# A change to a kernel

A Trainium2 kernel in raw Bass. Each change is traced through the code before it is run; then its result is given, and at the end why.

## The inputs

From the reference program:

~~~python
D_MODEL = 1024
BATCH = 1
SEQ = 256
DEPTH = 2
GRID_W = 64
CTX_LEN = 256
HEAD_DIM = 64
BLOCK = 128
WINDOW = 128
ROPE_BASE = 10000.0
NORM_EPS = 1e-6
NEG_INF = -1e30
N_BRANCH = 4
BRANCH_WIDTH = 256
RW_HEADS = 4
RW_WIDTH = RW_HEADS * HEAD_DIM
RW_DECAY_LORA = 64
RW_AAA_LORA = 64
RW_MV_LORA = 32
RW_GATE_LORA = 128
RW_GN_EPS = 64e-5
SW_HEADS = 4
SW_KV_HEADS = 2
MLA_HEADS = 4
MLA_NOPE = 64
MLA_ROPE = 32
MLA_V = 64
MLA_Q_RANK = 256
MLA_KV_RANK = 128
GA_HEADS = 4
GA_KV_HEADS = 2
D_FF = 3584
N_EXPERTS = 8
TOP_K = 2
D_FF_EXPERT = 3584
MOE_BLOCK = 128
IN_WIDTHS = (4 * RW_WIDTH,
             SW_HEADS * HEAD_DIM, SW_KV_HEADS * HEAD_DIM, SW_KV_HEADS * HEAD_DIM,
             MLA_Q_RANK, MLA_KV_RANK, MLA_ROPE,
             GA_HEADS * HEAD_DIM, GA_KV_HEADS * HEAD_DIM, GA_KV_HEADS * HEAD_DIM,
             N_BRANCH * D_MODEL)
kernel_name = 'hybrid_flow_backbone'
~~~

The reference program's inputs, by name, type and shape:

~~~text
x: float32 [1, 256, 1024]
c: float32 [1, 1024]
ctx: float32 [1, 256, 1024]
c_ctx: float32 [1024]
w_mod: float32 [2, 1024, 6144]
b_mod: float32 [2, 6144]
norm1: float32 [2, 1024]
norm2: float32 [2, 1024]
w_in: float32 [2, 1024, 6560]
w_branch: float32 [2, 4, 256, 1024]
w_out: float32 [2, 1024, 1024]
rw_mu: float32 [2, 2, 1024]
rw_w0: float32 [2, 2, 256]
rw_w1: float32 [2, 2, 256, 64]
rw_w2: float32 [2, 2, 64, 256]
rw_a0: float32 [2, 2, 256]
rw_a1: float32 [2, 2, 256, 64]
rw_a2: float32 [2, 2, 64, 256]
rw_v0: float32 [1, 256]
rw_v1: float32 [1, 256, 32]
rw_v2: float32 [1, 32, 256]
rw_g1: float32 [2, 256, 128]
rw_g2: float32 [2, 128, 256]
rw_k_k: float32 [2, 256]
rw_k_a: float32 [2, 256]
rw_r_k: float32 [2, 256]
rw_ln_w: float32 [2, 256]
rw_ln_b: float32 [2, 256]
sw_sink: float32 [2, 4]
mla_q_norm: float32 [2, 256]
mla_w_uq: float32 [2, 256, 384]
mla_kv_norm: float32 [2, 128]
mla_w_ukv: float32 [2, 128, 512]
ga_q_norm: float32 [2, 64]
ga_k_norm: float32 [2, 64]
ffn_w1: float32 [1, 1024, 3584]
ffn_w3: float32 [1, 1024, 3584]
ffn_w2: float32 [1, 3584, 1024]
moe_router: float32 [1, 1024, 8]
moe_w1: float32 [1, 8, 1024, 3584]
moe_w3: float32 [1, 8, 1024, 3584]
moe_w2: float32 [1, 8, 3584, 1024]
final_norm: float32 [1024]
~~~

## The kernel

This version passes the check below. Parts that the changes do not touch are left out, as marked.

~~~python
import numpy as np
import concourse.bass as bass
from concourse import mybir
from contextlib import ExitStack
P = 128
D = 1024
KD = D // P
CTX = 256
LAT = 256
TOK = CTX + LAT
DEPTH = 2
UW = 2048
# ... lines 13 to 21 left out
FT = FF // P
# ... lines 23 to 27 left out
MOD_UNITS = 6 * D // UC
# ... lines 29 to 58 left out
PROJ_UNITS, MERGE_UNITS, OUT_UNITS = 10, 20, 4
# ... lines 60 to 62 left out
EARLY_MODS = 2 * D // UC
EARLY_ORDER = [m for pair in range(EARLY_MODS // 2) for m in (pair, EARLY_MODS // 2 + pair)]
ATTENTION_MODS = ([(0, m) for m in range(EARLY_MODS, MOD_UNITS)] + [(1, m) for m in range(EARLY_MODS)],
                  [(1, m) for m in range(EARLY_MODS, MOD_UNITS)])
ATTENTION_IN = [EARLY_MODS + PROJ_UNITS]
ATTENTION_IN.append(ATTENTION_IN[0] + len(ATTENTION_MODS[0]) + MERGE_UNITS + OUT_UNITS + FFN_IN_UNITS + FFN_OUT_UNITS
                    + PROJ_UNITS)
MOD_AT = {(0, m): n for n, m in enumerate(EARLY_ORDER)}
for _at, _mods in zip(ATTENTION_IN, ATTENTION_MODS):
    MOD_AT.update({lm: _at + n for n, lm in enumerate(_mods)})
LAYER_UNITS = tuple([at - PROJ_UNITS + u for u in range(PROJ_UNITS)] + [at + len(mods) + u for u in range(rest)]
                    for at, mods, rest in zip(ATTENTION_IN, ATTENTION_MODS,
# ... lines 75 to 80 left out
ATT_AT, GATE_AT = 8, 2 * PROJ_UNITS
OUT_AT = GATE_AT + 2 * MERGE_UNITS
# ... lines 83 to 110 left out
        rows, cols = key
# ... lines 112 to 125 left out
def backbone(nc, wstream, small, vecs, consts, router, xin, out, known):
# ... lines 127 to 129 left out
    with ctx:
# ... lines 131 to 134 left out
        ring = sb("ring", [P, RING, UW])
# ... lines 136 to 164 left out
        bank = [ctx.enter_context(nc.psum_tensor(f"bank{i}", [P, TOK], F32)) for i in range(8)]
        unit_loaded = [sem(f"unit_loaded{i}") for i in range(RING)]
        moe_loaded = [sem(f"moe_loaded{i}") for i in range(MOE_RING)]
        unit_used = sem("unit_used")
# ... lines 169 to 176 left out
        def done(*step):
            name, value = book.known.get(step, ("products", 1))
            return by_name[name], value
# ... lines 180 to 185 left out
        def S(name, at=0, n=128):
# ... lines 187 to 194 left out
            return hats_of[d][:, 4 + q, :]
        def kh(d, q):
            return hats_of[d][:, 6 + q, :]
        def X(d, i, j):
            if d == 0:
                return T(i + j)
            at = SPARE[i] + j
            return ring[:, at // 4, at % 4 * TOK:(at % 4 + 1) * TOK]
        vt = T(VT_, 2).rearrange("p a b -> p (a b)").rearrange("p (c f) -> p c f", c=NCH)
        def whole(i):
            return T(i).rearrange("p (h t) -> p h t", h=4)
        def blocks(i):
            return T(i).rearrange("p (k h t) -> p k h t", k=2, h=4)
        DD, D2, FW = blocks(M_), blocks(M_ + 1), blocks(M_ + 2)
        FG_of = (blocks(FG_), blocks(FG_ + 1))
        EC, D8 = blocks(E0_), blocks(D8_)[:, 0]
        E1_of = (whole(E1_), whole(E1_ + 1))
        AR2_of = ((whole(AR2_), whole(AR2_ + 1)), (whole(AR2_ + 2), whole(AR2_ + 3)))
        def ends(d):
            return (rows(0), rows(1)) if d == 0 else (rows(1), rows(0))
        bk_of = (T(BK_), T(BK_ + 1))
        ORDER = {0: (0, 1, 2, 3), 1: (1, 0, 3, 2)}
        groups = [(d, c) for d in range(2) for c in ORDER[d]]
        def q_blocks(l):
            lat = [(CTX, TOK), (CTX + P, TOK)]
            return lat if l == DEPTH - 1 else lat + [(0, CTX), (P, CTX)]
# ... lines 221 to 231 stand in the diff
        norm_jobs = [("mla_q", [CQ, CQ + 1], 256), ("mla_kv", [CKV], 128), ("ga_q", [GAQ], HD), ("ga_q", [GAQ + 1], HD),
                     ("ga_k", [GAK], HD)]
        norm_bank = (6, 7, 4, 5, 6)
        def lo(l):
            return 0 if l < DEPTH - 1 else CTX
        def key_only(l, name):
            return 0 if name in ("swk", "gak", "kpe", "ga_k", "mla_kv") else lo(l)
        def acc_tokens(t):
            return Shifted(acc[:, t, :])
        def attention_products(l):
            q, a = slice(lo(l), TOK), slice(0, TOK)
            return [(CQ, P, q), (CQ + 1, P, q), (CKV, P, a), (KPE, 96, a), (GAQ, P, q), (GAQ + 1, P, q),
                    (GAK, P, a), (SWK, P, a), (SWQ, P, q), (SWQ + 1, P, q)]
        router_w = sb("router_w", [P, KD, EXPERTS])
        logit, pick1, pick2 = sb("logit", [P, 2, 8]), sb("pick1", [P, 2, 8]), sb("pick2", [P, 2, 8])
        picked = sb("picked", [P, 2, 8])
        scan8, gate8, rank8 = sb("scan8", [P, 2, 8]), sb("gate8", [P, 2, 8]), sb("rank8", [P, 2, 8])
        top = sb("top", [P, 2, 2])
        topd = sb("topd", [P, 2])
        over = sb("over", [P, 3, 8])
        over_f = sb("over_f", [P, 5])
        over_i = sb("over_i", [P, 5], I32)
        pass_rank, pass_gate = sb("pass_rank", [P, 2, PASSES + 1]), sb("pass_gate", [P, 2, PASSES + 1])
        ftm = T(0, 4).rearrange("p a b -> p (a b)").rearrange("p (t d) -> p t d", t=2)
        acc = T(4, 4).rearrange("p a b -> p (a b)").rearrange("p (k t) -> p k t", k=KD)
# ... lines 257 to 261 left out
        ring_low = part("weights_low", [P, RING, UW], ring_at)
# ... lines 263 to 266 left out
        h_low = part("h_low", [P, KD, TOK], hT_at)
        h_parts = {"rwkv": (split_tiles("h_high_rwkv", 28), split_tiles("h_low_rwkv", 36)),
                   "attention": (split_tiles("h_high_attention", 28), split_tiles("h_low_attention", 36)),
                   "gates": (split_tiles("h_high_gates", 8), h_low),
                   "ffn": (split_tiles("h_high_ffn", 30), h_low)}
# ... lines 272 to 305 left out
        def _(sp):
# ... lines 307 to 311 left out
            scratch = {units[0] + u: l for l, units in enumerate(LAYER_UNITS) for u in (5, 6, 7)}
# ... lines 313 to 330 left out
            def load(first, j, q):
                s = q % MOE_RING
                sp.wait_ge(moe_used, j * MOE_UNITS + ((EXPERTS + 1) * MOE_UNITS + q - MOE_RING + 1))
                sp.dma_start(moe_slot(s)[0], wstream[first + q]).then_inc(moe_loaded[s], 16)
# ... lines 335 to 337 left out
            first = first_unit(0)
            for q in range(AHEAD):
                load(first, 0, q)
            with sp.If(again > 0):
                with sp.Fori(0, again) as j:
                    first = first_unit(j)
                    for q in range(AHEAD, MOE_UNITS):
                        load(first, j, q)
                    first = first_unit(j + 1)
                    for q in range(AHEAD):
                        load(first, j + 1, q)
# ... lines 349 to 353 left out
        def _(pe):
            def mm(o, lhsT, rhs, first=True, last=True):
                return nc.tensor.matmul(o, lhsT, rhs, start=first, stop=last)
            def three(o, left, right, first, last):
                mm(o, left[0], right[0], first, False)
                mm(o, left[0], right[1], False, False)
                return mm(o, left[1], right[0], False, last)
            half = [0]
            def next_half():
                j = half[0]
                half[0] += 1
                u, cols = half_at(j)
                pe.wait_ge(*done("weights low", j))
                return j, wh[:, j % 4, :], ring_low[:, u % RING, cols]
            def half_done(ins, j, *step):
                u, _ = half_at(j)
                ins.then_inc(*tick(unit_used if j % 2 else products, *step))
                book.same(step, ("used", j))
            def project(o, w, stage, l, cols, width=P):
                high, low = h_parts[stage]
                for k in range(KD):
                    pe.wait_ge(*done("h low", stage, l, k))
                    left = (w[0][:, k * P:k * P + width], w[1][:, k * P:k * P + width])
                    ins = three(o, left, (high[:, k, cols], low[:, k, cols]), k == 0, k == KD - 1)
                return ins
            def mod_row(l, m, b):
                u = MOD_AT[l, m]
                pe.wait_ge(unit_loaded[u % RING], 16 * (u // RING + 1))
                w = ring[:, u % RING, :]
                for k in range(KD):
                    g = k % 4
                    ins = mm(bank[b][32 * g:32 * g + 32, 0:UC], csil[:, k, :], w[:, k * UC:(k + 1) * UC],
                             k < 4, k >= 4)
                ins.then_inc(*tick(unit_used, "mod row product", l, m))
            def mod_turn(l, m, half, b):
                pe.wait_ge(*done("mod row", l, m))
                for c in range(2):
                    at = (half * 2 + c) * P
                    ins = mm(bank[b][:, UC + 2 * c:UC + 2 * c + 2], T(ROWS)[:, at:at + P], C("sel", 2))
                ins.then_inc(*tick(products, "mod product", l, m))
            def first_modulation():
                pe.wait_ge(*done("csil rest"))
                for n in range(EARLY_MODS + 1):
                    if n < EARLY_MODS:
                        if n >= 2:
                            pe.wait_ge(*done("mod row", 0, EARLY_ORDER[n - 2]))
                        mod_row(0, EARLY_ORDER[n], n % 2)
                    if n >= 1:
                        if n >= 3:
                            pe.wait_ge(*done("mod", 0, EARLY_ORDER[n - 3]))
                        mod_turn(0, EARLY_ORDER[n - 1], (n - 1) % 2, 3 - n % 2)
# ... lines 405 to 412 left out
            def rwkv_in(l):
                for i, t in enumerate(IN_ORDER):
                    j, *w = next_half()
                    if i >= 4:
                        pe.wait_ge(*done("f0", l, IN_ORDER[i - 4]))
                    half_done(project(bank[i % 4][:], w, "rwkv", l, slice(0, TOK)), j, "f product", l, t)
# ... lines 419 to 428 left out
            def inner(l):
# ... lines 430 to 433 left out
                for n, name in enumerate(("w1", "a1", "g1") + (("v1",) if l else ())):
# ... lines 435 to 438 left out
            def direction(l, d):
                half_rows = slice(HD * d, HD * d + HD)
                for j in range(2):
                    if d == 0:
                        pe.wait_ge(*done("inner", l, "a1" if j else "w1"))
                    else:
                        pe.wait_ge(*(done("v gate", l, j) if l else done("kk root", l, j)))
# ... lines 446 to 520 left out
            def carry_across(l, m):
                first, second = ends(groups[m][0])
                pe.wait_ge(*done("W", l, m))
                for p in range(2):
                    pe.wait_ge(*done("u", l, m, p))
                    for q in range(2):
                        ins = mm(bank[6 + p][second, P + q * HD:P + (q + 1) * HD], FW[first, 1, 2 * p + q, :],
                                 uu[first, p, q, :])
# ... lines 529 to 546 left out
            def carry_y(l, m):
                d, c = groups[m]
                if c * CH >= lo(l):
# ... lines 550 to 565 left out
            def gram_blocks(l, n):
                d, c = groups[n]
                first, second = ends(d)
# ... lines 569 to 585 left out
                for q in range(2):
                    for p in range(2):
                        ins = mm(bank[2 + p][second, (4 + q) * HD:(5 + q) * HD], ar_of[d][rows(p), q, c, 0, second],
                                 bh(d, q)[rows(p), of_chunk(first)])
# ... lines 590 to 594 left out
            def across_second(l, n):
                first, second = ends(groups[n][0])
                pe.wait_ge(*done("G2", l, n))
                pe.wait_ge(*done("FC", l, n))
                across(bank[3], first, FW[:, 0], FG_of[n % 2][:, 1], second).then_inc(*tick(products, "W product", l, n))
            def solve(l, n):
                d, c = groups[n]
                first, second = ends(d)
# ... lines 603 to 675 left out
            def attention_in(l):
                outs, own_cols, lat = attention_products(l), slice(lo(l), TOK), slice(CTX, TOK)
                def product(n):
                    j, *w = next_half()
# ... lines 680 to 682 left out
                    half_done(project(bank[n % 4][:, cols], w, "attention", l, cols), j, "attention product", l, n)
# ... lines 684 to 721 left out
                def rotate(n):
# ... lines 723 to 725 left out
                    elif name in ("gaq", "gak"):
# ... lines 727 to 738 left out
                def values(b):
                    if b == 0:
                        both.extend(next_half() for _ in range(2))
# ... lines 742 to 745 left out
                    for k in range(KD):
# ... lines 747 to 749 left out
                        if b == 3 and k == 3:
                            half_done(ins, j, "values half", l)
                    if b == 1:
                        ins.then_inc(*tick(products, "values product", l, 0))
                    elif b == 3:
                        half_done(ins, j, "values product", l, 1)
# ... lines 756 to 794 left out
            def attention(l):
                pairs, mods = pairs_of(l), ATTENTION_MODS[l]
                def scores(n):
                    br, q, nk, _, hs = pairs[n]
                    if n == 0:
                        pe.wait_ge(*done("roped", l, len(rope_jobs) - 1))
                        pe.wait_ge(*done("v taken", l, 1))
                        pe.wait_ge(*done("k taken", l, 3))
                        pe.wait_ge(*done("kpe spread", l, 3))
                        pe.wait_ge(*done("values taken", l, 1))
                    if n >= 2:
                        pe.wait_ge(*done("exp", l, n - 2, 1))
                        pe.wait_ge(*done("max", l, n - 2))
                    band = br == 0 and q >= CTX
                    for a in range(0, nk, LAT):
                        masked = band and a == CTX
                        for s, h in enumerate(hs):
                            if br == 1:
                                left, right = T(QC + h)[0:96, q:q + P], T(KC + h)[0:96, a:a + LAT]
                            else:
                                tq, tk = ((SWQ, SWK), None, (GAQ, GAK))[br]
                                half_rows = slice(HD * (h // 2), HD * (h // 2) + HD)
                                left, right = T(tq + h % 2)[half_rows, q:q + P], T(tk)[half_rows, a:a + LAT]
                            ins = mm(bank[2 * (n % 2) + s][:, a:a + LAT], left, right, True, not masked)
                        if masked:
                            for s in range(2):
                                ins = mm(bank[2 * (n % 2) + s][:, a:a + LAT], C("ident"),
                                         C("band", LAT, (q - CTX) // P * LAT), False, True)
                    ins.then_inc(*tick(products, "scores", l, n))
                def head(n):
                    br, q, nk, _, hs = pairs[n]
                    for s in range(2):
                        pe.wait_ge(*done("turned", l, n, s))
                        if n:
                            pe.wait_ge(*done("head out", l, n - 1, s))
                    for b in range(nk // P):
                        for s, h in enumerate(hs):
                            if br == 1:
                                v = T(VC, 2).rearrange("p a (b f) -> p (a b) f", f=256)[:, b, h * HD:(h + 1) * HD]
                            else:
                                v = T((SWV, None, GAV)[br])[:, b * P + h // 2 * HD:b * P + h // 2 * HD + HD]
                            ins = mm(bank[6][rows(h), 0:P], v, T(PTB + s)[:, b * P:(b + 1) * P], b == 0, b == nk // P - 1)
                    ins.then_inc(*tick(products, "head", l, n))
                def turn(n):
                    for s in range(2):
                        pe.wait_ge(*done("probs", l, n, s))
                        if n:
                            pe.wait_ge(*done("turned", l, n - 1, s))
                        for b in range(pairs[n][2] // P):
                            ins = nc.tensor.transpose(bank[4 + s][:, b * P:(b + 1) * P],
                                                      T(PB[n % 3 * 2 + s])[:, b * P:(b + 1) * P], C("ident"))
                        ins.then_inc(*tick(products, "turn", l, n, s))
# ... lines 847 to 875 stand in the diff
                        if n >= 4:
                            pe.wait_ge(*done("merged", l, n - 4))
                        j, *w = both[i % 2]
                        for k in range(2):
                            y = i // 2 * 2 + k
                            at = slice(y * P, (y + 1) * P)
                            pe.wait_ge(*done("y low", l, y))
                            ins = three(bank[4 + n % 4][:, cols], (w[0][:, at], w[1][:, at]),
                                        (y_high[y // 4][:, y % 4, cols], y_low[:, y, cols]), k == 0, k == 1)
                        if i < 6:
                            ins.then_inc(*tick(products, "branch product", l, n))
                        else:
                            half_done(ins, j, "branch product", l, n)
                for t in range(KD):
                    j, *w = next_half()
                    if t >= 4:
                        pe.wait_ge(*done("residual", l, 1, t - 4))
                    else:
                        pe.wait_ge(*done("gate", l, 31))
                    for k in range(KD):
                        at = slice(k * P, (k + 1) * P)
                        pe.wait_ge(*done("m low", l, k))
                        ins = three(bank[t % 4][:, cols], (w[0][:, at], w[1][:, at]),
                                    (m_high[:, k, cols], m_low[:, k, cols]), k == 0, k == KD - 1)
                    half_done(ins, j, "out product", l, t)
                    if t >= 1:
                        mean_square(("n2", l), cols, 4, range(t - 1, t))
                mean_square(("n2", l), cols, 4, range(KD - 1, KD))
            def dense_ffn(l):
                for p in range(PAIRS):
                    for part_ in range(2):
                        for c in range(2):
                            t = 2 * p + c
                            j, *w = next_half()
                            if t >= 4:
                                pe.wait_ge(*done("silu" if part_ == 0 else "hidden", l, t - 4))
                            ins = project(bank[4 * part_ + t % 4][:], w, "ffn", l, slice(0, TOK))
                            half_done(ins, j, "w1" if part_ == 0 else "w3", l, t)
# ... lines 914 to 917 left out
                last = range(FT - 3, FT)
                for k in range(FT - 3):
                    j, *w = next_half()
# ... lines 921 to 925 left out
                    half_done(ins, j, "down half", l, k)
                held = {}
                for t in range(KD):
                    for k in last:
                        if t == 0:
                            held[k] = next_half()
# ... lines 932 to 934 left out
                        if t == KD - 1:
                            half_done(ins, j, *(("down product", l, t) if k == FT - 1 else ("down half", l, k)))
# ... lines 937 to 980 left out
            def expert_pass(i):
                def three(o, left, cols, q, first, last):
                    high, low = moe_high(q), moe_slot(q)[1]
                    mm(o, left[0], high[:, cols], first, False)
                    mm(o, left[0], low[:, cols], False, False)
                    return mm(o, left[1], high[:, cols], False, last)
# ... lines 987 to 1001 left out
                for p in range(PAIRS):
# ... lines 1003 to 1021 left out
                    if p == 3:
                        pe.wait_ge(*in_pass(i, "gates picked"))
# ... lines 1024 to 1026 left out
                        ins.then_inc(*tick(e_products, "gates turned"))
                pe.wait_ge(*in_pass(i, "tokens picked"))
                for b in range(2):
                    pe.wait_ge(*(in_pass(i, "added", 3) if b else in_pass(i, "gates kept")))
# ... lines 1031 to 1051 left out
            pe.wait_ge(*done("first picked"))
            for b in range(2):
                gather_tokens(b).then_inc(*tick(products, "first gathered", b))
# ... lines 1055 to 1062 left out
            pe.wait_ge(*done("last kept", 0))
            pe.wait_ge(*done("last kept", 1))
            for g in range(4):
                if g >= 2:
                    pe.wait_ge(*done("last added", g - 2))
                scatter_rows(g).then_inc(*tick(products, "last scattered", g))
# ... lines 1069 to 1072 left out
        def _(act):
# ... lines 1074 to 1096 left out
            def h_high(stage, l, k, cols):
                high, _ = h_parts[stage]
                f(high[:, k, cols], hT[:, k, cols], ACT.Copy).then_inc(*tick(scalars, "h high", stage, l, k))
            def modulate(l, which, cols_of, stage=None, some=range(KD)):
                for k in some:
                    act.wait_ge(*done("x scaled", (f"n{which}", l), k))
                    act.wait_ge(*done("gains", l, which - 1, k // 2))
                    act.wait_ge(*done("mod", l, EARLY_MODS // 2 + k // 2 if which == 1 else MOD_UNITS - 1))
                    for n, (cols, s) in enumerate(cols_of):
# ... lines 1106 to 1108 left out
                    if stage and k > some[0]:
                        act.wait_ge(*done("h", l, which, k - 1))
                        h_high(stage, l, k - 1, slice(0, TOK))
                if stage:
                    act.wait_ge(*done("h", l, which, some[-1]))
                    h_high(stage, l, some[-1], slice(0, TOK))
# ... lines 1115 to 1126 left out
            def mod_row(l, m, half, b):
                act.wait_ge(*done("mod row product", l, m))
                f(T(ROWS)[:, half * UC:(half + 1) * UC], bank[b][:, 0:UC], ACT.Copy).then_inc(*tick(scalars, "mod row", l, m))
            def mod_bias(l, m, b):
                act.wait_ge(*done("mod product", l, m))
                for c in range(2):
                    ins = f(modT[:, l, 2 * m + c, :], bank[b][:, UC + 2 * c:UC + 2 * c + 2], ACT.Identity,
                            bias=V("b_mod", 48 * l + 2 * m + c))
                ins.then_inc(*tick(scalars, "mod", l, m))
            both = [(slice(0, CTX), 1), (slice(CTX, TOK), 0)]
            for n in range(EARLY_MODS + 1):
                if n < EARLY_MODS:
                    if n >= 2:
                        act.wait_ge(*done("mod product", 0, EARLY_ORDER[n - 2]))
                    mod_row(0, EARLY_ORDER[n], n % 2, n % 2)
                if n >= 1:
                    mod_bias(0, EARLY_ORDER[n - 1], 3 - n % 2)
# ... lines 1144 to 1155 left out
            for l in range(DEPTH):
# ... lines 1157 to 1162 left out
                def inner():
                    for n, (name, func, dst) in enumerate((("w1", ACT.Tanh, TH_), ("a1", ACT.Copy, AH_),
# ... lines 1165 to 1188 left out
                def gates_up():
# ... lines 1190 to 1192 left out
                    if l:
                        for j, tile in enumerate((GH_, VH_)):
                            act.wait_ge(*done("v product", l, j))
                            f(T(tile), bank[4 + j][:], ACT.Sigmoid, bias=V("v0", j)).then_inc(*tick(scalars, "v gate", l, j))
                for i, t in enumerate(IN_ORDER):
# ... lines 1198 to 1238 left out
                def across_second(n):
                    first, _ = ends(groups[n][0])
                    copy(FW[first, 1], by_head(3, 0, first), ("W", "W product"), n)
# ... lines 1242 to 1273 left out
                cols = slice(lo(l), TOK)
                act.wait_ge(*done("group end", l, 7))
                for k in range(KD):
                    h_high("attention", l, k, slice(0, TOK))
# ... lines 1278 to 1289 left out
                def taken(n):
# ... lines 1291 to 1294 left out
                    if n >= 2:
                        weights_high(at + min(ATT_AT + n + 5, GATE_AT))
                def norm_squares(n):
# ... lines 1298 to 1300 left out
                    for i, t in enumerate(tiles):
# ... lines 1302 to 1337 left out
                for i in range(2):
                    act.wait_ge(*done("values product", l, i))
                    for n, tile in enumerate((GAV, SWV)):
                        ins = f(T(tile)[:, i * UC:(i + 1) * UC].rearrange("p (b f) -> p b f", b=2),
                                bank[2 + i][:].rearrange("p (b n f) -> p n b f", b=2, n=2)[:, n], ACT.Copy)
                    ins.then_inc(*tick(scalars, "values taken", l, i))
                for i in range(2):
                    act.wait_ge(*done("v up", l, i))
                    f(T(VC + i), bank[6 + i][:], ACT.Copy).then_inc(*tick(scalars, "v taken", l, i))
                pairs, mods = pairs_of(l), ATTENTION_MODS[l]
                scale = [HD ** -0.5, 96 ** -0.5, HD ** -0.5]
                def probs(n):
                    br, q, nk, i, hs = pairs[n]
                    act.wait_ge(*done("max", l, n))
                    if n >= 2:
                        act.wait_ge(*done("probs", l, n - 2, 1))
                    if n >= 3:
                        act.wait_ge(*done("turn", l, n - 3, 1))
                    for s in range(2):
                        u = 2 * (n % 2) + s
                        if br == 0:
                            f(es[:, u:u + 1], V("sink", 4 * l + 2 * i + s), ACT.Exp, bias=nm[:, u:u + 1])
                        f(T(PB[n % 3 * 2 + s])[:, 0:nk], bank[u][:, 0:nk], ACT.Exp, scale=scale[br], bias=nm[:, u:u + 1],
                          accum_out=dn[:, u:u + 1]).then_inc(*tick(scalars, "exp", l, n, s))
                def turned(n):
                    nk = pairs[n][2]
                    for s in range(2):
                        act.wait_ge(*done("turn", l, n, s))
                        if n:
# ... lines 1367 to 1388 stand in the diff
                def m_part(k):
                    act.wait_ge(*done("merged", l, k // 2 * 8 + 6 + k % 2))
                    f(m_high[:, k, cols], T(MT + k)[:, cols], ACT.Copy).then_inc(*tick(scalars, "m high", l, k))
                for n in range(32):
                    act.wait_ge(*done("gate product", l, n))
# ... lines 1394 to 1401 stand in the diff
                weights_high(at + OUT_AT + 4)
                if l == 0:
                    act.dma_start(sm[:], small[1]).then_inc(small_loaded, 16)
                squares(("n2", l), cols, (l, 1), 4, at + FFN_AT, KD if l else KD // 2)
                modulate(l, 2, both if l == 0 else both[1:], "ffn" if l == 0 else None)
                if l == 0:
                    weights_high(at + FFN_AT + 4)
                    for t in range(FT):
                        act.wait_ge(*done("w1", l, t))
                        if t >= 2:
                            act.wait_ge(*done("hidden", l, t - 2))
                        f(T(28 + t % 2), bank[t % 4][:], ACT.Silu).then_inc(*tick(scalars, "silu", l, t))
                        weights_high(at + FFN_AT + t // 2 * 4 + (5 if t % 2 == 0 else 8))
                    for k in range(FT):
                        weights_high(at + DOWN_AT + k + 1)
                        act.wait_ge(*done("hidden", l, k))
                        if k >= 4:
                            act.wait_ge(*done("used", at + DOWN_AT + k - 4))
                        f(hid_high[:, k % 4, :], T(k), ACT.Copy).then_inc(*tick(scalars, "hidden high", l, k))
            for q in range(AHEAD):
                act.wait_ge(moe_loaded[q], 16)
                f(moe_high(q), moe_slot(q)[0], ACT.Copy).then_inc(*tick(scalars, "first high", q))
            for i in range(4):
                act.wait_ge(*done("tokens turned", i))
                f(ftm[:, i // 2, i % 2 * 512:i % 2 * 512 + 512], bank[2 + i][:], ACT.Copy)\
                    .then_inc(*tick(scalars, "tokens kept", i))
            act.wait_ge(*done("top two"))
            f(topd[:], topd[:], ACT.Exp).then_inc(*tick(scalars, "top exp"))
            def expert_pass(i):
# ... lines 1431 to 1445 left out
                for p in range(PAIRS):
# ... lines 1447 to 1453 left out
                    if p == 3:
                        keep(ptg, bank[0][:, 0:LAT], ("gates turned",), "gates kept")
# ... lines 1456 to 1469 left out
            for b in range(2):
                act.wait_ge(*done("first gathered", b))
                f(xh[:, 4 * b:4 * b + 4, :], bank[b][:].rearrange("p (k t) -> p k t", k=4), ACT.Copy)\
                    .then_inc(*tick(scalars, "first kept", b))
# ... lines 1474 to 1483 left out
            f(dn[:, 3:4], V("eps"), ACT.Copy).then_inc(*tick(scalars, "last kept", 0))
            squares(("final",), slice(CTX, TOK), (1, 2), 2)
        @block.vector
        def _(dve):
# ... lines 1488 to 1497 left out
            def gains(l, which, pair=None):
                first, count = (0, KD) if pair is None else (2 * pair, 2)
                dve.wait_ge(*done("mod", l, (MOD_UNITS - 1 if which else EARLY_MODS - 1) if pair is None else
                                  EARLY_MODS // 2 + pair))
                sc = modT[:, l, 24 * which + 8 + first:24 * which + 8 + first + count, :]
                g = V(("norm1", "norm2")[which], KD * l + first, count).unsqueeze(2).to_broadcast([P, count, 2])
                step(vx.scalar_tensor_tensor(gain[:, l, which, first:first + count], sc, 1.0, g, ALU.add, ALU.mult),
                     "gains", l, which, first // 2)
# ... lines 1506 to 1508 left out
            def scale_x(tag, cols, l=None, stage=None):
# ... lines 1510 to 1519 left out
                for k in range(KD + 4 if stage else KD):
                    if k >= 4 and stage:
                        if early and k in (8, 10):
                            gains(0, 0, k // 2 - 2)
                            if k == 10:
                                weights_low(1)
                        h_low(stage, l, k - 4, slice(0, TOK))
# ... lines 1527 to 1529 left out
            def weights_low(upto):
                while split[0] < upto:
                    j = split[0]
                    split[0] += 1
                    u, cols = half_at(j)
                    dve.wait_ge(*done("weights high", j))
                    step(vx.tensor_tensor(ring_low[:, u % RING, cols], ring[:, u % RING, cols],
                                          wh[:, j % 4, :].bitcast(F32), ALU.subtract), "weights low", j)
            def h_low(stage, l, k, cols):
                high, low = h_parts[stage]
                dve.wait_ge(*done("h high", stage, l, k))
                step(vx.tensor_tensor(low[:, k, cols], hT[:, k, cols], high[:, k, cols].bitcast(F32), ALU.subtract),
                     "h low", stage, l, k)
            def h_lows(stage, l, cols):
                for k in range(KD):
                    h_low(stage, l, k, cols)
# ... lines 1546 to 1549 left out
            def features(l):
                at = LAYER_START[l]
                weights_low(at + 4)
                for i, t in enumerate(IN_ORDER):
# ... lines 1554 to 1560 left out
                    weights_low(min(at + i + 5, at + ATT_AT))
# ... lines 1562 to 1598 left out
            def values(l, j):
                if l == 0:
                    step(vx.tensor_copy(vfirst[:, j, :], T(V_ + j)), "v", l, j)
                else:
                    dve.wait_ge(*done("v gate", l, j))
# ... lines 1604 to 1609 left out
            def running_sums(l, d, j):
                dve.wait_ge(*done("decay", l, d, j))
                w, s = X(d, LW_, j), X(d, Q_, j)
                chain(vx.tensor_scalar(w, w, -float(np.exp(-0.5)), None, ALU.mult))
# ... lines 1614 to 1662 left out
            def carry_state(l, m):
# ... lines 1664 to 1669 left out
                if c * CH >= lo(l):
# ... lines 1671 to 1678 left out
            def carry_y(l, m):
                d, c = groups[m]
                if c * CH >= lo(l):
# ... lines 1682 to 1730 left out
            def solve(l, n):
# ... lines 1732 to 1752 left out
                elif n < 4:
                    rates(l, 1, n - 2)
                    hats(l, 1, n - 2)
                elif n >= 6:
                    weights_low(LAYER_START[l] + ATT_AT + 2 * n - 10)
# ... lines 1758 to 1772 left out
            def head_norm(l):
                cols = slice(lo(l), TOK)
                own()
                h_lows("attention", l, slice(0, TOK))
# ... lines 1777 to 1788 left out
                weights_low(LAYER_START[l] + ATT_AT + 5)
# ... lines 1790 to 1796 left out
            def attention_prep(l):
                at, lat = LAYER_START[l] + ATT_AT, slice(CTX, TOK)
                def norm(n):
# ... lines 1800 to 1804 left out
                    for i, t in enumerate(tiles):
# ... lines 1806 to 1819 left out
                weights_low(at + 8)
                norm(0)
                norm(1)
                weights_low(at + 11)
                norm(2)
                norm(3)
                weights_low(at + 12)
# ... lines 1827 to 1833 left out
            def attention(l):
                pairs = pairs_of(l)
# ... lines 1836 to 1838 left out
                def maxima(n):
                    br, q, nk, i, hs = pairs[n]
                    dve.wait_ge(*done("scores", l, n))
                    if n >= 2:
                        dve.wait_ge(*done("exp", l, n - 2, 1))
                    for u in (2 * (n % 2), 2 * (n % 2) + 1):
                        ins = vx.reduce_max(mx[:, u:u + 1], bank[u][:, 0:nk], AX.X)
                    chain(ins)
                    if br == 0:
                        chain(vx.scalar_tensor_tensor(mx[:, both(n)], mx[:, both(n)], scale[br],
                                                      V("sink", 4 * l + 2 * i, 2), ALU.mult, ALU.max))
                    step(vx.tensor_scalar(nm[:, both(n)], mx[:, both(n)], -1.0 if br == 0 else -scale[br], None, ALU.mult),
                         "max", l, n)
                def probs(n):
                    br, q, nk, i, hs = pairs[n]
                    dve.wait_ge(*done("exp", l, n, 1))
                    if br == 0:
                        chain(vx.tensor_tensor(dn[:, both(n)], dn[:, both(n)], es[:, both(n)], ALU.add))
                    chain(vx.reciprocal(rs[:, both(n)], dn[:, both(n)]))
                    for s in range(2):
                        u, pr = 2 * (n % 2) + s, T(PB[n % 3 * 2 + s])[:, 0:nk]
                        step(vx.tensor_scalar(pr, pr, rs[:, u:u + 1], None, ALU.mult), "probs", l, n, s)
                def head_out(n):
                    br, q, nk, i, hs = pairs[n]
                    dve.wait_ge(*done("head", l, n))
                    for s, h in enumerate(hs):
                        step(vx.tensor_copy(T(2 * (br + 1) + h // 2)[rows(h), q:q + P], bank[6][rows(h), 0:P]),
                             "head out", l, n, s)
                for n in range(steps_of(l)):
                    if n < len(pairs):
                        maxima(n)
                    if 1 <= n <= len(pairs):
# ... lines 1871 to 1876 stand in the diff
                g0 = (2, 5)[which - 1] * 8 + t
                segs = [(slice(0, CTX), 1), (slice(CTX, TOK), 0)][(0 if lo(l) == 0 else 1):]
                for cols, s in segs:
                    ins = vx.scalar_tensor_tensor(xT[:, t, cols], src[:, cols], modT[:, l, g0, s:s + 1], xT[:, t, cols],
                                                  ALU.mult, ALU.add)
                step(ins, "residual", l, which, t)
# ... lines 1883 to 1891 stand in the diff
                def m_low_part(k):
                    dve.wait_ge(*done("m high", l, k))
                    step(vx.tensor_tensor(m_low[:, k, cols], T(MT + k)[:, cols], m_high[:, k, cols].bitcast(F32),
                                          ALU.subtract), "m low", l, k)
                for n in range(32):
                    cp, i, c = n // 8, n % 8 // 2, n % 2
                    if n % 8 == 0:
                        weights_low(at + GATE_AT + 10 * cp + 12)
                    dve.wait_ge(*done("branch product", l, n))
                    dve.wait_ge(*done("gate", l, n))
                    m = T(MT + 2 * cp + c)[:, cols]
                    if i == 0:
                        step(vx.tensor_tensor(m, T(SG + n % 8)[:, cols], bank[4 + n % 4][:, cols], ALU.mult),
                             "merged", l, n)
                    else:
                        chain(vx.tensor_tensor(T(MTMP)[:, cols], T(SG + n % 8)[:, cols], bank[4 + n % 4][:, cols],
                                               ALU.mult))
                        step(vx.tensor_tensor(m, m, T(MTMP)[:, cols], ALU.add), "merged", l, n)
                        own()
                    if cp == 3 and n % 8 < 6:
                        m_low_part(n % 8)
                m_low_part(6)
                m_low_part(7)
                weights_low(at + OUT_AT + 4)
                for t in range(KD):
                    dve.wait_ge(*done("out product", l, t))
                    residual(l, 1, t, bank[t % 4])
                    weights_low(min(at + OUT_AT + t + 5, at + OUT_AT + KD))
                    if l == 0 and t >= KD // 2:
                        weights_low(at + FFN_AT + t - KD // 2 + 1)
            step(vx.memset(csil[:, :, 2:32], 0.0), "csil rest")
            dve.wait_ge(vec_loaded, 16)
            for l in range(DEPTH):
# ... lines 1925 to 1935 left out
                scale_x(("n2", l), slice(lo(l), TOK), l, None if l else "ffn")
                if l == 0:
                    at = LAYER_START[l]
                    weights_low(at + FFN_AT + 4)
                    for t in range(FT):
                        if t % 2 == 0:
                            weights_low(at + FFN_AT + 2 * t + 6)
# ... lines 1943 to 1945 left out
                        weights_low(at + FFN_AT + (2 * t + 7 if t % 2 == 0 else 2 * t + 6))
                    for k in range(FT):
                        weights_low(at + DOWN_AT + k + 1)
# ... lines 1949 to 1954 left out
                    weights_low(LAYER_START[1] + 1)
# ... lines 1956 to 1959 left out
            for n, pick in enumerate((pick1, pick2)):
# ... lines 1961 to 1981 left out
            dve.wait_ge(*done("first high", 0))
# ... lines 1983 to 1987 left out
            step(pick_tokens(0), "first picked")
            for q in range(1, AHEAD):
                dve.wait_ge(*done("first high", q))
                rest(q)
            for b in range(2):
                dve.wait_ge(*done("first kept", b))
                step(vx.tensor_tensor(xl[:, 4 * b:4 * b + 4, :], bank[b][:].rearrange("p (k t) -> p k t", k=4),
                                      xh[:, 4 * b:4 * b + 4, :].bitcast(F32), ALU.subtract), "first low", b)
            own()
            dve.sem_inc(e_vectors, per_pass(e_vectors))
            dve.wait_ge(*done("top exp"))
# ... lines 1999 to 2023 left out
            def expert_pass(i):
                dve.wait_ge(*in_pass(i - 1, "gates turned"))
# ... lines 2026 to 2028 left out
                ins.then_inc(*tick(e_vectors, "gates picked"))
# ... lines 2030 to 2082 left out
            step(vx.memset(rs[:, 3:4], 0.0), "last kept", 1)
            for g in range(4):
                dve.wait_ge(*done("last scattered", g))
                step(add_rows(g), "last added", g)
# ... lines 2087 to 2096 left out
def layouts(x, ctx, c, c_ctx, w_mod, b_mod, norm1, norm2, w_in, w_branch, w_out, rw_mu, rw_w0, rw_w1, rw_w2,
# ... lines 2098 to 2129 left out
    def merge(l):
        gates = w_in[l].reshape(KD, P, -1)[:, :, 2464:]
        wb = w_branch[l].reshape(KD, P, D)
        for cp in range(4):
            for i in range(4):
                put(gates[:, :, i * D + cp * UC:i * D + (cp + 1) * UC])
            put(wb[:, :, cp * UC:(cp + 1) * UC])
# ... lines 2137 to 2147 left out
    for lm in ATTENTION_MODS[0]:
# ... lines 2149 to 2155 left out
    for lm in ATTENTION_MODS[1]:
# ... lines 2157 to 2160 left out
    for i in range(EXPERTS):
        wide = e[i, :2 * PAIRS].reshape(PAIRS, 2, P, KD // 2, 2, UC)
        for n, m in enumerate((moe_w1, moe_w3)):
# ... lines 2164 to 2261 left out
~~~

## The check

Each version is built for the chip and then run in the instruction-level simulator with its race detector on. The run must end, and the outputs must be finite and agree with the reference within bounds. A version can fail by a data race, a semaphore race, a deadlock, NaN or inf, wrong values, a read of memory that it has not written, or a refusal by the build. The simulator fills memory that was never written with NaN and refuses most reads of bytes that still belong to an earlier tile. The race detector takes semaphore waits and drains, with what follows from them, as order. Queue order serves between TensorE's matmuls and transposes, except in the row-tile case below; on another engine it does not order a compute instruction's write after an earlier compute instruction's read, whatever the distance. It also counts as data races, when nothing orders them, two engines on one PSUM bank and 32-partition quadrant, reads included; two matmuls from different row tiles of one tiling mode into one bank and quadrant; and two Pool instructions in which different Q7 cores both read or both write the same 16 partitions, the cores being counted from each operand's start partition. A wait on an engine's compute instruction covers its earlier compute instructions. Most reads of SBUF or PSUM bytes last written under another tensor's name are refused, padding included.

## Change 1, to the kernel above

~~~diff
--- before.py
+++ after.py
@@ -221,11 +221,12 @@
         def pairs_of(l):
             return [(br, q, nk, i, hs) for br in range(3) for q, nk in q_blocks(l) for i, hs in enumerate(((0, 3), (1, 2)))]
         def steps_of(l):
-            return max(len(pairs_of(l)) + 3, mod_step(l) + len(ATTENTION_MODS[l]))
-        def mod_step(l):
-            return 0 if l else 3
+            return max(len(pairs_of(l)) + 3, len(ATTENTION_MODS[l]))
         def weights_due(l, n):
-            return GATE_AT + 2 * (n - steps_of(l) + 3)
+            return GATE_AT + 2 * (n - len(pairs_of(l)) + 2)
+        def gate_tiles_of(l, n):
+            per, first = (1, 12) if l == 0 else (2, 8)
+            return range(max(0, per * (n - first)), max(0, min(KD, per * (n - first + 1))))
         rope_jobs = [("qc", 0), ("qc", 1), ("qc", 2), ("qc", 3), ("kpe", 0), ("gaq", 0), ("gaq", 1), ("gak", 0),
                      ("swk", 0), ("swq", 0), ("swq", 1)]
         rope_tile = {"swq": SWQ, "swk": SWK, "gaq": GAQ, "gak": GAK, "qc": QC, "kpe": KPE}
@@ -847,29 +848,34 @@
                 for n in range(steps_of(l)):
                     if n < len(pairs):
                         scores(n)
-                    m = n - mod_step(l)
-                    if 0 <= m < len(mods):
-                        if m:
-                            pe.wait_ge(*done("mod", *mods[m - 1]))
-                        mod_row(*mods[m], 7)
+                    if n < len(mods):
+                        if n:
+                            pe.wait_ge(*done("mod", *mods[n - 1]))
+                        mod_row(*mods[n], 7)
                     if 3 <= n < len(pairs) + 3:
                         head(n - 3)
                     if 2 <= n < len(pairs) + 2:
                         turn(n - 2)
-                    if 0 <= m < len(mods):
-                        mod_turn(*mods[m], m % 2, 7)
+                    if n < len(mods):
+                        mod_turn(*mods[n], n % 2, 7)
+                    if len(pairs) <= n < len(pairs) + 2:
+                        gate_product(l, n - len(pairs))
+            def gate_product(l, n):
+                cols = slice(lo(l), TOK)
+                j, *w = next_half()
+                if n >= 4:
+                    pe.wait_ge(*done("gate", l, n - 4))
+                else:
+                    pe.wait_ge(*done("exp", l, len(pairs_of(l)) - 2 + n // 2, 1))
+                half_done(project(bank[n % 4][:, cols], w, "gates", l, cols), j, "gate product", l, n)
             def merge(l):
                 cols = slice(lo(l), TOK)
                 last = len(pairs_of(l)) - 1
                 for cp in range(4):
-                    for i in range(8):
-                        j, *w = next_half()
-                        n = cp * 8 + i
-                        if n >= 4:
-                            pe.wait_ge(*done("gate", l, n - 4))
-                        elif n == 0:
-                            pe.wait_ge(*done("head out", l, last, 1))
-                        half_done(project(bank[n % 4][:, cols], w, "gates", l, cols), j, "gate product", l, n)
+                    for n in range(8 * cp if cp else 2, 8 * cp + 8):
+                        gate_product(l, n)
+                    if cp == 0:
+                        pe.wait_ge(*done("head out", l, last, 1))
                     both = [next_half() for _ in range(2)]
                     for i in range(8):
                         n = cp * 8 + i
@@ -1367,22 +1373,23 @@
                             act.wait_ge(*done("head", l, n - 1))
                         f(T(PTB + s)[:, 0:nk], bank[4 + s][:, 0:nk], ACT.Copy).then_inc(*tick(scalars, "turned", l, n, s))
                 for n in range(steps_of(l)):
-                    m = n - mod_step(l)
-                    if 0 <= m < len(mods):
-                        if m >= 2:
-                            act.wait_ge(*done("mod product", *mods[m - 2]))
-                        mod_row(*mods[m], m % 2, 7)
+                    if n < len(mods):
+                        if n >= 2:
+                            act.wait_ge(*done("mod product", *mods[n - 2]))
+                        mod_row(*mods[n], n % 2, 7)
                     if 2 <= n < len(pairs) + 2:
                         turned(n - 2)
-                    if 0 <= m < len(mods):
-                        mod_bias(*mods[m], 7)
+                    if n < len(mods):
+                        mod_bias(*mods[n], 7)
                     if n < len(pairs):
                         probs(n)
+                    for k in gate_tiles_of(l, n):
+                        if k == 0:
+                            act.wait_ge(*done("head", l, len(pairs) // 3 - 1))
+                        h_high("gates", l, k, cols)
                     if GATE_AT < weights_due(l, n):
                         weights_high(at + min(weights_due(l, n), GATE_AT + 4))
                 act.wait_ge(*done("head", l, len(pairs) - 1))
-                for k in range(KD):
-                    h_high("gates", l, k, cols)
                 def y_part(y):
                     act.wait_ge(*(done("branch a", l, y) if y < 2 else done("head out", l, len(pairs) - 1, 1)))
                     f(y_high[y // 4][:, y % 4, cols], T(y)[:, cols], ACT.Copy).then_inc(*tick(scalars, "y high", l, y))
@@ -1394,8 +1401,9 @@
                     if n >= 8:
                         act.wait_ge(*done("merged", l, n - 8))
                     f(T(SG + n % 8)[:, cols], bank[n % 4][:, cols], ACT.Sigmoid).then_inc(*tick(scalars, "gate", l, n))
-                    if n < 8:
-                        y_part(n)
+                    if n < 4:
+                        y_part(2 * n)
+                        y_part(2 * n + 1)
                     weights_high(at + GATE_AT + n // 8 * 10 + n % 8 + 5)
                 for k in range(KD):
                     m_part(k)
@@ -1871,6 +1879,8 @@
                         probs(n - 1)
                     if 3 <= n < len(pairs) + 3:
                         head_out(n - 3)
+                    for k in gate_tiles_of(l, n - 1):
+                        h_low("gates", l, k, slice(lo(l), TOK))
                     if GATE_AT < weights_due(l, n):
                         weights_low(LAYER_START[l] + min(weights_due(l, n), GATE_AT + 4))
             def residual(l, which, t, src):
@@ -1883,9 +1893,8 @@
             def merge(l):
                 cols = slice(lo(l), TOK)
                 at = LAYER_START[l]
-                h_lows("gates", l, cols)
                 for y in range(KD):
-                    weights_low(at + GATE_AT + min(y + 4, 8))
+                    weights_low(at + GATE_AT + y // 2 + 4)
                     dve.wait_ge(*done("y high", l, y))
                     step(vx.tensor_tensor(y_low[:, y, cols], T(y)[:, cols], y_high[y // 4][:, y % 4, cols].bitcast(F32),
                                           ALU.subtract), "y low", l, y)
~~~

### Trace

1. Hunks in order.
 - `steps_of`, `mod_step`, `weights_due`, `gate_tiles_of`: the mod rows always start at step 0, the gate weights are due relative to `len(pairs)`, and a new schedule covers eight h tiles.
 - PE `attention`: mod turns unshifted (bank 7); `gate_product(l, 0)` and `(l, 1)` now run at steps `len(pairs)` and `len(pairs)+1` (banks 0 and 1, `wh`, `ring_low`, semaphores `products`/`unit_used`). PE `merge` starts at product 2 and moves the `head out` wait.
 - ACT `attention`: mods unshifted; `h_high("gates", ...)` moves into the loop (tiles 8 to 15). ACT `merge`: two `y_part` calls per n for n < 4.
 - DVE `attention`: `h_low("gates", ...)` in the loop. DVE `merge`: `h_lows` dropped, `weights_low` target changed.

2. Constants. `UW = 2048` with `w[:, k * UC:(k + 1) * UC]` for 8 k gives UC = 256. So `MOD_UNITS` = 24 and `EARLY_MODS` = 8, and the mods lists hold 16 + 8 = 24 (l=0) and 16 (l=1). `q_blocks` gives 4 and 2 blocks, so there are 24 and 12 pairs. Steps are max(27, 24) = 27 and max(15, 16) = 16, the same totals as before. Gate products 0 and 1 fall at steps 24, 25 (l=0) and 12, 13 (l=1).

3. Banks of the early gate products. Do they hit score banks still being read? Pair 10 (l=1) has banks 0, 1 and pair 11 has 2, 3. Product 0 uses bank 0 and waits `done("exp", l, len(pairs_of(l)) - 2 + n // 2, 1)`, which is exp of pair 10; product 1 waits the same for bank 1. Products 2 and 3 wait exp 11. `probs` on ACT waits `max` first, so the DVE read is covered too. For l=0 it is pairs 22 and 23. Closed.

4. Are the h tiles ready, and can this cycle? l=0: ACT writes k = n-12 at n = 12..19; DVE writes low at 13..20. l=1: ACT writes 2 per step at n = 8..11, DVE at 9..12. PE product 0 at step 12 (l=1) waits `h low` for all k through `project`; DVE's last two come at DVE step 12, where `probs(11)` waits exp 11 and `head_out(9)` waits PE head 9, issued earlier in PE step 12. No cycle.

5. h tiles 8 to 15: do they overlay live attention tiles? At k = 0 ACT waits `done("head", l, len(pairs) // 3 - 1)`, pair 7 (l=0) or 3 (l=1): the end of branch 0. TensorE matmuls complete in program order (the Trainium skill's TensorE page), so earlier scores reading branch 0 tiles are done as well. Whether tiles 8..15 hold only branch 0 data depends on tile constants that are left out. `head_out` writes tiles 2..7 only. `h_low` is at `hT_at`, so its write is in place; `h_low` waits `h high` of the same k, and no printed attention line reads hT otherwise. The visible part closes.

6. Gate weights. DVE `weights_due` at n = len-1 is GATE_AT+2 and at n = len is GATE_AT+4. l=1: halves GATE_AT, +1 at step 11, +2, +3 at step 12. PE needs half GATE_AT at step 12, and ACT raises the high halves in the same steps. The fourfold `wh` needs halves up to GATE_AT-1 used, which belong to `attention_in`. Halves are taken 0, 1, then 2..7, then `both`: the same order as before. Closed.

7. Merge cadence. ACT n = 0 gives weights +5, n = 3 gives +8, and `y_part` covers y = 0..7 by n = 3. DVE asks +4 (y = 0, 1), +5 (2, 3), +6 (4, 5), +7 (6, 7). Product 3 needs half 3, done before merge; product 6 needs half 6, done at y = 6; product 7 needs half 7, the first of `weights_low(at + GATE_AT + 12)`, high since ACT n = 3. The later halves up to 11 need ACT n = 7, which needs product 7. No cycle. The moved `head out` wait stands before the branch products into banks 4..7, and `y low` orders the final bank 7 bias read. Closed.

8. Mod rows moved to step 0 for l=0. Is bank 7 free? `scores(0)` waits `v taken` 1, which ends the read of bank 7, and stands before `mod_row`. Next mods wait `done("mod", ...)`. Closed.

9. Ring units: does the stream order still match the use order? `LAYER_UNITS` puts the merge units after `len(mods)` mod units, at `at + len(mods) + u`. l=0: mods end at step 23 and gate products start at 24; in order. l=1: mods 0..15 run at steps 0..15, yet gate products 0 and 1 run at steps 12 and 13. So the first gate unit (relative index 16) is finished before mods 14 and 15 (relative 14 and 15) are read. Before the change every mod of l=1 preceded the merge.

10. What counts that? `ins.then_inc(*tick(unit_used, "mod row product", l, m))` gives one per mod unit, and `half_done` gives `unit_used if j % 2 else products`: exactly one increment per unit. Half GATE_AT = 20 is even, 21 is odd, so product 1 at step 13 increments `unit_used`. Relative counts: after `mod_row` 13, 14; after product 1, 15.

11. Who waits on it? The ring loader stands in lines 313 to 330, left out. The printed expert loader waits a plain count, `... + q - MOE_RING + 1`; one increment per unit fits the same form for the main ring, a wait for u - RING + 1. Under that form relative count 15 releases the load of unit 14 + RING into the slot of mod 14. PE reads that slot at step 14, behind `pe.wait_ge(unit_loaded[u % RING], ...)`, already met by the old load. Nothing else printed holds the DMA back: the read and the overwrite would be unordered. One increment later the same holds for mod 15. Were the loader to wait by `done("mod row product", ...)`, the recorded value would follow the new order and no race would arise; the loader's form cannot be read here.

12. Would the early use deadlock instead? Unit 16 needs mod 16 - RING used. PE can reach `mod_row(12)` before product 0, since ACT's `mod_bias(11)` precedes its `weights_high` at step 11. For any RING of 4 or more there is no cycle.

13. Weighing. Banks, weights, merge cadence and h ordering close. The riskiest point is the second layer's gate unit released ahead of two mod units on a semaphore that ticks once per unit. If the loader counts, it overwrites mod 14's slot while PE may still read it. That is the likeliest first failure, a data race; second comes an overlap of tiles 8..15 that the omitted constants would decide, also a race. The forecast is a data race, with a pass possible if the loader waits by named steps.

Verdict before the run: it fails with a data race (chance of passing: 36 in 100).

### Result

The version failed with a data race.

~~~text
RaceCondition: Single-core race (core 0)
WRITE(ring) without proper synchronization with prior op READ(ring) which is PE instruction #8363, but this WRITE is only synchronized with PE instructions through #8362. The current op is SDMA packets on HWDGE queue of SP (qSPDynamicHW) engines 0,1,2,3,4,5,6,7,8,9,10,11,12,13,14,15 (#138 on engine 0).
Prior Instruction I-12113 :  PE Matmult wait:S[unit_loaded0]>=544 out=[dt.float32@bank7_set:[[512, 32], [1, 256]]] in=[dt.float32@ring_set:[[8192, 128], [1, 256]], dt.float32@csil_set:[[256, 128], [1, 32]]] start_tensor_calc=True stop_tensor_calc=False tile_size=(128, 32) tile_position=(0, 0) 
Current Instruction I-352 :  SP DMACopy wait:S[unit_used]>=133 out=[dt.float32@ring_set:[[8192, 128], [1, 2048]]] in=[dt.float32@wstream_set+35651584:[[2048, 128], [1, 2048]]] queue=qSPDynamicHW mode=Copy oob_is_err=True cce_op=AluOpType.bypass single_packet=False ant_dge_precooked=True  update:S[unit_loaded0]+=16
~~~

## Trying a fix

Steps 9 to 11 found it. With `RING` 4, `unit_loaded0` >= 544 marks unit 132, relative unit 14: PE #8363 is `mod_row`'s read. SP's `unit_used` >= 133 is met by product 1's early increment. Product 1 must follow every `mod_row`, as the loader counts increments.

~~~diff
--- before.py
+++ after.py
@@ -859,6 +859,7 @@
                     if n < len(mods):
                         mod_turn(*mods[n], n % 2, 7)
-                    if len(pairs) <= n < len(pairs) + 2:
-                        gate_product(l, n - len(pairs))
+                    first_gate = max(len(pairs), len(mods) - 2)
+                    if first_gate <= n < first_gate + 2:
+                        gate_product(l, n - first_gate)
             def gate_product(l, n):
                 cols = slice(lo(l), TOK)
~~~

Layer 1 now runs products 0 and 1 at steps 14 and 15. Product 0 increments only `products`; product 1 increments `unit_used` after mod 15, so the count follows unit order. Layer 0 keeps steps 24 and 25. Weights and h tiles do not wait for the moved products, so no new cycle appears. The rest of layer 1's merge, which the failing run may not have reached, could still hide a fault; a pass is likely. Chance of passing: 88 in 100.

The patched version passed the check.

The pass confirms the cure: product 1 now follows mod 15, so the count runs in unit order at each release. The patched version was not run on a chip. Layer 1 gives up starting the two products at steps 12 and 13. Product 0 still runs before mod 15, harmlessly, as its even half leaves `unit_used` alone; by that count it could have stayed at step 12, which no run tested. The sentence that weights do not wait for the moved products holds only for the halves asked for in the attention loop, `GATE_AT` to `GATE_AT + 3`. Later units do wait: the load of relative unit 20 waits for the increment of product 1. That closes no cycle, as product 1 needs none of those units.

## Why change 1 failed

The rule is the code's: a load released by a plain use count is safe where the count cannot reach the awaited value before the slot's old unit is read, or where another wait holds the load back until then. Units that finish in stream order give the first, and here nothing gave the second. Before the change, the second layer's 16 mods all preceded every gate product. A chip would be exposed too: the Trainium skill's overview calls unsynchronised access to the same memory a real hazard. The result stops at the race and does not show wrong values.

The trace in hindsight. Steps 9 to 11 decided it, with the right pair, and they hold. Step 11 rested on the left-out main loader, inferred from the printed expert loader; the count in SP's wait settles that doubt. Step 12's condition on RING is met at 4. Step 5 left open whether tiles 8 to 15 are free, because constants are left out; the patched version keeps those early `h_high` and `h_low` writes and passed, so the check found no such overlap there. Step 13's second-place fault is therefore not seen in it.

To carry over. When work that consumes streamed units is moved earlier, list the new consumption order against the load order for each layer; if slots are freed by a plain use count, one unit used out of turn can free a slot whose unit is still unread, unless another wait holds that load back.
